# A change to a kernel

A Trainium2 kernel in Tile. Each change is traced through the code before it is run; then its result is given, and at the end why.

## The inputs

From the reference program:

~~~python
D_MODEL = 1024
BATCH = 1
SEQ = 512
DEPTH = 2
DEC_BATCH = 1
DEC_SEQ = 256
PAST_LEN = 128
HEAD_DIM = 64
A_WIDTH = D_MODEL // 2
A_HEADS = A_WIDTH // HEAD_DIM
B_WIDTH = D_MODEL - A_WIDTH
IN_AB = 3 * A_WIDTH + 3 * B_WIDTH
DILATED_BRANCHES = ((128, 1), (512, 4), (2048, 16))
CONV_WIDTH = 3
ROPE_THETA = 500000.0
ROPE_DIM = HEAD_DIM // 4
RWKV_HEAD = 64
RWKV_HEADS = D_MODEL // RWKV_HEAD
DECAY_LORA = 64
AAA_LORA = 64
GATE_LORA = 128
GN_EPS = 64e-5
N_MEM = 256
CA_HEADS = 4
CA_HEAD_DIM = D_MODEL // CA_HEADS
FF_RAW = -(-8 * D_MODEL // 3)
D_FF = -(-FF_RAW // 256) * 256
N_EVEN = (DEPTH + 1) // 2
N_ODD = DEPTH // 2
RMS_EPS = 1e-6
NEG_INF = -1e30
kernel_name = 'hybrid_dilated_conv_rwkv7_encoder'
~~~

The reference program's inputs, by name, type and shape:

~~~text
x_prompt: float32 [1, 512, 1024]
x_sample: float32 [1, 256, 1024]
mem_prompt: float32 [1, 256, 1024]
mem_sample: float32 [1, 256, 1024]
norm_mix: float32 [2, 1024]
norm_cross: float32 [2, 1024]
norm_mem: float32 [2, 1024]
norm_ffn: float32 [2, 1024]
norm_final: float32 [1024]
ab_w_in: float32 [1, 1024, 3072]
ab_w_out: float32 [1, 1024, 1024]
ab_conv: float32 [1, 3, 512]
rw_mu: float32 [1, 6, 1024]
rw_wr: float32 [1, 1024, 1024]
rw_wk: float32 [1, 1024, 1024]
rw_wv: float32 [1, 1024, 1024]
rw_wo: float32 [1, 1024, 1024]
rw_w0: float32 [1, 2, 1024]
rw_w1: float32 [1, 2, 1024, 64]
rw_w2: float32 [1, 2, 64, 1024]
rw_a0: float32 [1, 2, 1024]
rw_a1: float32 [1, 2, 1024, 64]
rw_a2: float32 [1, 2, 64, 1024]
rw_g1: float32 [1, 1024, 128]
rw_g2: float32 [1, 128, 1024]
rw_kk: float32 [1, 1024]
rw_ka: float32 [1, 1024]
rw_rk: float32 [1, 16, 64]
rw_lnx_w: float32 [1, 1024]
rw_lnx_b: float32 [1, 1024]
ca_wq: float32 [2, 1024, 1024]
ca_wkv: float32 [2, 1024, 2048]
ca_wo: float32 [2, 1024, 1024]
ffn_wgu: float32 [2, 1024, 5632]
ffn_wdown: float32 [2, 2816, 1024]
~~~

## The kernel

This version passes the check below. Parts that the changes do not touch are left out, as marked.

~~~python
import copy
import itertools
from contextlib import ExitStack, contextmanager
import concourse.bass as bass
import concourse.tile as tile
from concourse import mybir
from concourse.masks import make_identity
F32 = mybir.dt.float32
F32R = mybir.dt.float32r
I32 = mybir.dt.int32
AF = mybir.ActivationFunctionType
OP = mybir.AluOpType
# ... lines 13 to 16 left out
SP, SS = 512, 256
T = SP + SS
SEQS = ((0, SP), (SP, T))
# ... lines 20 to 28 left out
class Net:
    def __init__(self, ctx, tc, a, xs=None):
# ... lines 31 to 33 left out
        self.cst = pool("cst")
        self.tp = pool("tp", 2)
        self.W, self.seqs = T, SEQS
        self.slots, self.wide = None, False
# ... lines 38 to 44 left out
    def at(self, n):
        f = copy.copy(self)
        f.W, f.seqs = n, ((0, n),)
        return f
    def sm(self, *shape):
# ... lines 50 to 52 left out
        t = self.psm.tile([128, 512], F32, name="sm" if self.psm is not self.pmm else "mm")[:, :n]
# ... lines 54 to 59 left out
    def save_x(self, to, q):
        s0, s1 = SEQS[q]
        for m in range(KT):
            self.nc.sync.dma_start(to[q][m], self.x[m][:, s0:s1])
    def of(self, q):
        s0, s1 = SEQS[q]
        f = self.at(s1 - s0)
        f.x = [x[:, s0:s1] for x in self.x]
        return f
    def normed_of(self, q):
        s0, s1 = SEQS[q]
        xs, rstd = self.normed
        return [(h[:, s0:s1], l[:, s0:s1]) for h, l in xs], rstd[:, s0:s1]
# ... lines 73 to 78 left out
        self.wp = pool("wp", 2)
        self.xsp = pool("xsp")
        self.nrm = pool("nrm")
        self.bigs, self.small = (pool("bigs"), NBIG), small
        self.open_psum()
    def open_psum(self):
        self.pd = ExitStack()
        pool = lambda name, bufs: self.pd.enter_context(self.tc.tile_pool(name=name, bufs=bufs, space=PSUM, reuse_waits="tile"))
        self.pmm = pool("pmm", self.nmm)
        self.psm = pool("psm", 2)
    def close_dense(self):
        self.pd.close()
        self.dn.close()
    @contextmanager
    def phase(self, name="ph"):
        with self.tc.tile_pool(name=name, bufs=1, reuse_waits="tile") as p:
            old, self.ph = getattr(self, "ph", None), p
            yield p
            self.ph = old
    def consts(self):
# ... lines 99 to 105 stand in the diff
        self.par = self.cst.tile([128, n], F32, name="par")
        nc.sync.dma_start(self.par, a["par"])
        self.mu = self.cst.tile([128, 2, 48], F32, name="mu")
        m = self.par[:, self.col["rw_mu"]:self.col["rw_mu"] + 48]
        nc.gpsimd.tensor_scalar(self.mu[:, 0], m, -1.0, 1.0, op0=OP.mult, op1=OP.add)
        nc.gpsimd.tensor_scalar(self.mu[:, 1], m, 0.5, None, op0=OP.mult)
        self.gmu = self.cst.tile([128, 2, 48], F32, name="gmu")
        c = self.col["norm_mix"] + KT
        nc.gpsimd.tensor_mul(self.gmu.rearrange("p a (i m) -> p (a i) m", m=KT), self.mu.rearrange("p a (i m) -> p (a i) m", m=KT),
                             self.par[:, c:c + KT].unsqueeze(1).to_broadcast([128, 12, KT]))
    def p(self, name, i, m):
        c = self.col[name] + i * 8 + m
        return self.par[:, c:c + 1]
    def load_x(self, srcs):
        self.first = {}
        for h in range(0, KT, 2):
            if h in (2, 4):
                self.first[256 * (4 - h)] = next(self.wcols(self.a["ab_w_in"][0], 0, 8, 256 * (4 - h), 128))
            for src, (s0, s1) in zip(srcs, SEQS):
                self.nc.sync.dma_start(self.xt[:, h:h + 2, s0:s1], src[h * 128:(h + 2) * 128, :].rearrange("(k p) t -> p k t", p=128))
    def rsqrt(self, v, n, eps, scale):
        w = self.tp.tile([128, 16], F32, name="rs_w")
        self.nc.vector.tensor_scalar(w[:, :n], v, scale, eps, op0=OP.mult, op1=OP.add)
        return self.rsqrt_of(w, n)
    def rsqrt_of(self, w, n):
        v = self.nc.vector
        y = self.tp.tile([128, 16], F32, name="rs_y")
        t = self.tp.tile([128, 16], F32, name="rs_t")
        b = self.tp.tile([128, 16], I32, name="rs_b")
        v.tensor_single_scalar(b[:, :n], w[:, :n].bitcast(I32), 1, op=OP.arith_shift_right)
        v.tensor_scalar(y[:, :n].bitcast(I32), b[:, :n], -1.0, float(0x5f3759df), op0=OP.mult, op1=OP.add)
        for _ in range(3):
            v.tensor_mul(t[:, :n], y[:, :n], y[:, :n])
            v.scalar_tensor_tensor(t[:, :n], t[:, :n], -0.5, w[:, :n], op0=OP.mult, op1=OP.mult)
            v.scalar_tensor_tensor(y[:, :n], t[:, :n], 1.5, y[:, :n], op0=OP.add, op1=OP.mult)
        return y
    def spread(self, y, n):
# ... lines 143 to 146 left out
        for t0 in range(0, n, 4):
            k = min(4, n - t0)
            ps = self.sm(k * 128)
            for t in range(k):
                nc.tensor.transpose(ps[:, t * 128:(t + 1) * 128], bc[:, t0 + t, :], self.ident)
            self.last = nc.scalar.copy(r[:, t0 * 128:(t0 + k) * 128], ps)
        return r
    def square(self, m, x, acc=None, quick=False):
        nc = self.nc
        if m == 0:
            acc = self.nrm.tile([128, self.W], F32, name="acc", bufs=1)
            nc.scalar.activation(acc, x, AF.Square)
        else:
            sq = self.big("sq")
            nc.scalar.activation(sq, x, AF.Square)
            if quick and m == KT - 1:
                return acc, sq
            nc.gpsimd.tensor_add(acc, acc, sq)
        return acc
    def rstd(self, acc, spread=True):
        nc, n = self.nc, self.W // 128
        ps = self.sm(8)
# ... lines 169 to 175 stand in the diff
    def pair(self, tag="xs", bufs=16):
        if not self.slots:
            pool = self.xsp if tag == "xs" else self.ph
            return [pool.tile([128, self.W], F32R, name=tag, bufs=bufs) for _ in range(2)]
        if self.W > 256:
            return [self.slot(n)[:, :512].bitcast(F32R) for n in "ab"]
        t = self.slot("b").bitcast(F32R)
        return t[:, :256], t[:, 256:512]
    def slot(self, n):
        return self.slots.tile([128, 514], F32, name="f" + n, bufs=8)
    def split(self, src, g=None, tag="xs", bufs=16):
        nc = self.nc
        hi, lo = self.pair(tag, bufs)
        if g is None:
            nc.scalar.copy(hi, src)
            nc.vector.tensor_sub(lo, src, hi.bitcast(F32))
        else:
            nc.scalar.activation(hi, src, AF.Copy, scale=g)
            nc.vector.scalar_tensor_tensor(lo, src, g, hi.bitcast(F32), op0=OP.mult, op1=OP.subtract)
        return hi, lo
    def norm_in(self, name, l):
        out, ps = [], None
        for m in range(KT):
            out.append(self.split(self.x[m], self.p(name, l, m)))
# ... lines 200 to 205 left out
    def wcols(self, w, r0, nk, c0, n, keep=None):
# ... lines 207 to 214 left out
        for g0 in range(c0, c0 + n, W):
            g = min(W, c0 + n - g0)
            raw = self.wp.tile([128, nk, W], F32, name="wraw", bufs=2)
            nc.sync.dma_start(raw[:, :, :g], w[r0:r0 + nk * 128, g0:g0 + g].rearrange("(k p) c -> p k c", p=128))
            for j in range(0, g, cw):
                m = min(cw, g - j)
                hi = self.wp.tile([128, nk, cw], F32R, name="whi", bufs=3)
                lo = self.wp.tile([128, nk, cw], F32R, name="wlo", bufs=3)
                nc.scalar.copy(hi[:, :, :m], raw[:, :, j:j + m])
                nc.vector.tensor_sub(lo[:, :, :m], raw[:, :, j:j + m], hi[:, :, :m].bitcast(F32))
                for i in range(0, m, 128):
                    if keep:
                        nc.sync.dma_start(self.kept((*keep, (g0 + j + i) // 128), nk), lo[:, :, i:i + 128].bitcast(F32))
                    yield [(hi[:, k, i:i + 128], lo[:, k, i:i + 128]) for k in range(nk)]
    def wtiles(self, seq):
        nc = self.nc
        pool = self.slots or self.ph
        def load():
            for parts, nk, *scale in seq:
                for k0 in range(0, nk, 4):
# ... lines 235 to 242 left out
                    lows = scale if scale and len(scale[0].shape) == 3 else ()
                    for f in () if lows else scale:
                        nc.vector.tensor_mul(raw[:, :n], raw[:, :n], f[:, k0:k0 + n].unsqueeze(2).to_broadcast([128, n, 128]))
                    hi = pool.tile([128, 4, 128], F32R, name="thi", bufs=3)
                    lo = pool.tile([128, 4, 128], F32R, name="tlo", bufs=3)
                    nc.scalar.copy(hi[:, :n], raw[:, :n])
                    if lows:
                        nc.sync.dma_start(lo[:, :n].bitcast(F32), lows[0][:, k0:k0 + n])
                    else:
                        (nc.gpsimd if self.slots else nc.vector).tensor_sub(lo[:, :n], raw[:, :n], hi[:, :n].bitcast(F32))
                    yield [(hi[:, k, :], lo[:, k, :]) for k in range(n)]
        it = load()
        cur = next(it, None)
        while cur:
            nxt = next(it, None)
            yield from cur
            cur = nxt
    def abreast(self, ws, xs):
        ps = [self.pmm.tile([128, self.W], F32, name="mm") for _ in ws]
# ... lines 262 to 265 left out
    def mm(self, ps, w, xs, start=True, stop=True):
        for _ in self.mms(ps, w, xs, start, stop):
            pass
    def products(self, ps, pairs):
        for k, (a, b) in enumerate(pairs):
            for j, (u, v) in enumerate(((0, 0), (0, 1), (1, 0))):
                self.nc.tensor.matmul(ps, lhsT=a[u], rhs=b[v], start=k == 0 and j == 0, stop=k == len(pairs) - 1 and j == 2)
    def mms(self, ps, w, xs, start=True, stop=True):
        nc = self.nc
        n = len(xs) if type(xs) is list else KT
        for k in range(n):
            xh, xl = xs[k] if type(xs) is list else next(xs)
            wh, wl = w[k] if type(w) is list else next(w)
            for s0, s1 in self.seqs:
                nc.tensor.matmul(ps[:, s0:s1], lhsT=wh, rhs=xh[:, s0:s1], start=start and k == 0, stop=False)
                nc.tensor.matmul(ps[:, s0:s1], lhsT=wh, rhs=xl[:, s0:s1], start=False, stop=False)
                nc.tensor.matmul(ps[:, s0:s1], lhsT=wl, rhs=xh[:, s0:s1], start=False, stop=stop and k == n - 1)
            if (k + 1) % PIECE[self.W] == 0 and k + 1 < n:
                yield
    def ffn(self, l, given=None, groups=((0, 8), (8, 16), (16, 22)), keep=None, outs=None):
# ... lines 286 to 298 left out
        for h0, h1 in groups:
            hid = []
            for j in range(h0, h1, 2):
# ... lines 302 to 304 left out
                for i in range(2):
# ... lines 306 to 312 left out
                    nc.scalar.activation(th, g, AF.Tanh, scale=0.5)
# ... lines 314 to 318 left out
                    nc.vector.scalar_tensor_tensor(u, pu, 0.5, rstd, op0=OP.mult, op1=OP.mult)
                    nc.vector.tensor_mul(u, u, g)
                    nc.vector.scalar_tensor_tensor(u, th, 1.0, u, op0=OP.add, op1=OP.mult)
                    if keep is None:
                        hid.append(self.split(u, tag="hid"))
                    else:
                        hid.append(self.at(SP).split(u[:, :SP], tag="hid"))
                        f = self.at(SS)
                        f.ph = self.hs
                        keep.append(f.split(u[:, SP:], tag="hs", bufs=2 * (h1 - h0)))
# ... lines 329 to 332 left out
    def ffn_down(self, l, h0, hid, low=None):
        n = len(hid)
        for m, w in enumerate(self.wcols(self.a["ffn_wdown"][l], h0 * 128, n, 0, D, low)):
# ... lines 336 to 338 left out
    def ffn_small(self, l, x, hid, part, h):
# ... lines 340 to 342 left out
        xs, acc = self.norm_in("norm_ffn", l)
        rstd = self.rstd(acc)
        for m in range(KT):
            nc.sync.dma_start(x[m], part[m])
# ... lines 347 to 349 left out
        for h0 in range(h, NH, 4):
            h1 = min(h0 + 4, NH)
            ws += [([gu[:, c:c + 128]], 8, self.lows["gu", c // 128]) for j in range(h0, h1) for c in (j * 128, DFF + j * 128)]
            g0 = max(g for g, _ in LATE if g <= h0)
# ... lines 354 to 356 left out
        for h0 in range(h, NH, 4):
            h1 = min(h0 + 4, NH)
            for j in range(h0, h1):
# ... lines 360 to 372 left out
                hi, lo = hid[j - h0]
# ... lines 374 to 381 left out
    def mem_norm(self):
# ... lines 383 to 398 left out
    def mem_kv(self, l):
        nc, a = self.nc, self.a
        kvd = self.kvd[l]
        hl = []
# ... lines 403 to 408 left out
        for m, w in enumerate(self.wcols(a["ca_wkv"][l], 0, 8, 0, 2 * D)):
            ps = self.pmm.tile([128, self.W], F32, name="mm")
            yield from self.mms(ps, w, hl)
            k = self.big("kv")
            nc.scalar.copy(k, ps)
            if m >= KT:
                p2 = self.sm(4, 128)
                for t in range(4):
                    nc.tensor.transpose(p2[:, t, :], k[:, t * 128:(t + 1) * 128], self.ident)
                k = self.big("kv")
                nc.scalar.copy(k, p2.rearrange("p t c -> p (t c)"))
            nc.sync.dma_start(kvd[m], k)
            yield
    def ca(self, l, kv):
        nc, a = self.nc, self.a
        KV = {}
        def load(h):
            for m in (2 * h, 2 * h + 1):
                for i, n in ((m, "K"), (KT + m, "V")):
                    t = self.at(512).big("kvr")
                    nc.sync.dma_start(t, self.kvd[l][i])
                    hl = [kv.tile([128, 512], F32R, name=n + s, bufs=2 if n == "K" else 3) for s in "hl"]
                    nc.scalar.copy(hl[0], t)
                    nc.gpsimd.tensor_sub(hl[1], t, hl[0].bitcast(F32))
                    KV[n, m] = hl
        wq, = ahead(self.wcols(a["ca_wq"][l], 0, 8, 0, D))
        xs, acc = self.norm_in("norm_cross", l)
        load(0)
        def query(h, st):
            st["q"] = []
            first = self.abreast([next(wq), next(wq)], xs) if h == 0 else None
            for i in range(2):
# ... lines 441 to 445 left out
                st["q"].append(self.split(ps, tag="q", bufs=6))
                yield
        def attend(h, st):
            q = st["q"]
            pT = [self.ph.tile([128, 2, T], F32R, name="pT" + s, bufs=1) for s in "hl"]
            def turn(p, t2):
                p2 = self.psm.tile([128, 2, 2, 128], F32, name="sm")
                for i in range(2):
                    for f in range(2):
                        nc.tensor.transpose(p2[:, f, i, :], p[:, i, f * 128:(f + 1) * 128], self.ident)
                hi, lo = cut(pT, slice(None), slice(t2 * 256, t2 * 256 + 256))
                p2 = p2.rearrange("p f i t -> p f (i t)")
                nc.scalar.copy(hi, p2)
                nc.vector.tensor_sub(lo, p2, hi.bitcast(F32))
            todo = None
            for t2 in range(3):
                s = t2 // 2
                ps = self.psm.tile([128, 2, NMEM], F32, name="sm")
                for i in range(2):
                    t = 2 * t2 + i
                    self.products(ps[:, i], [(cut(q[k], slice(t * 128, t * 128 + 128)),
                                              cut(KV["K", 2 * h + k], slice(s * NMEM, (s + 1) * NMEM))) for k in range(2)])
                mx = self.tp.tile([128, 2], F32, name="mx")
                nc.vector.reduce_max(mx, ps, axis=AX.X, negate=True)
                nc.vector.tensor_mul(mx, mx, r16[:, 2 * t2:2 * t2 + 2])
                p = self.big("p")[:, :2 * NMEM].rearrange("p (i k) -> p i k", k=NMEM)
                den = self.tp.tile([128, 2], F32, name="den")
                for i in range(2):
                    nc.scalar.activation(p[:, i], ps[:, i], AF.Exp, bias=mx[:, i:i + 1], scale=r16[:, 2 * t2 + i:2 * t2 + i + 1],
                                         accum_out=den[:, i:i + 1])
                nc.vector.reciprocal(den, den)
                for i in range(2):
                    nc.vector.tensor_scalar_mul(p[:, i], p[:, i], den[:, i:i + 1])
                if todo:
                    turn(*todo)
                todo = p, t2
                yield
            turn(*todo)
            yield
            st["o"] = []
            for c in range(2):
                ps = self.pmm.tile([128, T], F32, name="mm")
                for s, (s0, s1) in enumerate(SEQS):
                    v = KV["V", 2 * h + c]
                    self.products(ps[:, s0:s1], [(cut(v, slice((2 * s + f) * 128, (2 * s + f + 1) * 128)),
                                                  cut(pT, f, slice(s0, s1))) for f in range(2)])
                st["o"].append(self.split(ps, tag="o", bufs=4))
                yield
        def out(h, st):
            for m, w in enumerate(self.wcols(a["ca_wo"][l], h * 256, 2, 0, D)):
                ps = self.pmm.tile([128, T], F32, name="mm")
                self.mm(ps, w, st["o"])
# ... lines 498 to 500 left out
        st = [{} for _ in range(4)]
        weave((query(0, st[0]), 2))
        r16 = self.tp.tile([128, 8], F32, name="r16")
        nc.vector.tensor_scalar(r16[:, :6], self.rstd(acc, False)[:, :6], 1.0 / 16, None, op0=OP.mult)
        for h in range(4):
            if h < 3:
                load(h + 1)
            dense = itertools.chain(out(h - 1, st[h - 1]) if h else (), query(h + 1, st[h + 1]) if h < 3 else ())
            weave((attend(h, st[h]), 6), (dense, 4 * (h > 0) + 2 * (h < 3)))
        weave((out(3, st[3]), 4))
    def mixer0_tables(self, pool):
        nc, a = self.nc, self.a
        BF, NS = mybir.dt.bfloat16, 896
        self.cnt = pool.tile([128, NS], BF, name="cnt")
        self.mask = pool.tile([128, NS], BF, name="mask")
        H = NS // 4
        ts = [self.at(512).big("tab") for _ in range(3)]
        df, f, g, d, b = [t[:, c:c + H] for t in ts for c in (0, 256)][:5]
        d, b = d.bitcast(I32), b.bitcast(I32)
        for c0 in range(0, NS, H):
            cnt, mask = self.cnt[:, c0:c0 + H], self.mask[:, c0:c0 + H]
            nc.gpsimd.iota(d, pattern=[[1, H]], base=c0 - 384, channel_multiplier=-1)
            nc.vector.tensor_copy(df, d)
            for i, (win, dil) in enumerate(((128, 1), (512, 4), (2048, 16))):
                nc.vector.tensor_scalar(g, df, float(win // 2), None, op0=OP.is_le)
                nc.vector.scalar_tensor_tensor(f, df, float(-(win // 2)), g, op0=OP.is_ge, op1=OP.mult)
                if dil > 1:
                    nc.vector.tensor_single_scalar(b, d, dil - 1, op=OP.bitwise_and)
                    nc.vector.tensor_copy(g, b)
                    nc.vector.scalar_tensor_tensor(f, g, 0.0, f, op0=OP.is_equal, op1=OP.mult)
# ... lines 531 to 534 left out
            nc.vector.tensor_scalar(mask, cnt, 0.0, -1e30, op0=OP.is_equal, op1=OP.mult)
    def mixer0(self):
# ... lines 537 to 539 left out
        xs = [self.split(x, self.p("norm_mix", 0, m)) for m, x in enumerate(self.x)]
        ps = None
# ... lines 542 to 550 left out
        def proj(col, scale=1.0):
            ps = early.pop(col, None) or product(col)
            z = self.big("z")
            nc.vector.scalar_tensor_tensor(z, ps, scale, rstd, op0=OP.mult, op1=OP.mult)
# ... lines 555 to 557 left out
        early[1024] = product(1024, "py", bufs=1)
        def rotary(z):
            r = self.big("r")
            nc.vector.stream_shuffle(r, z, shuf)
            for s0, s1 in SEQS:
                nc.vector.tensor_mul(r[:, s0:s1], r[:, s0:s1], self.rot[1][:, :s1 - s0])
                nc.gpsimd.tensor_mul(z[:, s0:s1], z[:, s0:s1], self.rot[0][:, :s1 - s0])
            nc.vector.tensor_add(z, z, r)
            hi, lo = self.pair("qk", 8)
            nc.scalar.copy(hi, z)
            nc.gpsimd.tensor_sub(lo, z, hi.bitcast(F32))
            return hi, lo
        def keys(p, o):
            o["k"] = rotary(proj(512 + p * 128))
            yield
            o["q"] = rotary(proj(p * 128, 0.125))
            yield
        def values(p, o):
            o["v"] = proj(1024 + p * 128)
            yield
        def turned(o):
            v = o["v"]
            V = o["V"] = [self.ph.tile([128, 6, 128], F32R, name="V" + s, bufs=1) for s in "hl"]
            for h in range(2):
                ps = self.psm.tile([128, 3, 128], F32, name="sm")
                for i in range(3):
                    nc.tensor.transpose(ps[:, i, :], v[:, (3 * h + i) * 128:(3 * h + i + 1) * 128], self.ident)
                hi, lo = cut(V, slice(3 * h, 3 * h + 3))
                nc.scalar.copy(hi, ps)
                nc.vector.tensor_sub(lo, ps, hi.bitcast(F32))
# ... lines 588 to 632 stand in the diff
            yield
            h = proj(2560 + p * 128)
            nc.vector.tensor_mul(u, u, h)
            yield
            yb = proj(1536 + p * 128)
            nc.vector.tensor_scalar_mul(h, u, self.cw(1, p))
            for s0, s1 in SEQS:
                for j, x, y in ((0, 0, 1), (2, 1, 0)):
# ... lines 641 to 647 stand in the diff
            wb = self.wcols(w_out, 512 + p * 128, 1, 0, D)
            for m in range(KT):
                ps = self.pmm.tile([128, T], F32, name="mm")
                self.mm(ps, next(wa), [o["ya"]], stop=False)
                self.mm(ps, next(wb), [o["yb"]], start=False)
                nc.vector.tensor_add(self.x[m], self.x[m], ps)
                if m % 2:
                    yield
        st = [{} for _ in range(4)]
# ... lines 657 to 673 stand in the diff
        return self.par[:, c:c + 1]
    def mixer1_tables(self, c):
        nc = self.nc
        self.tri = c.tile([128, 2, 128], F32, name="tri2")
        with self.tc.tile_pool(name="tri", bufs=1) as t:
            v = t.tile([128, 128], F32, name="cmp")
            nc.gpsimd.iota(v, pattern=[[1, 128]], base=0, channel_multiplier=-1, allow_small_or_imprecise_dtypes=True)
            tri = t.tile([128, 2, 128], F32, name="tri")
            for d in range(2):
                for r in range(2):
                    for q in range(2):
                        strict = q == d
                        nc.vector.tensor_scalar(tri[64 * r:64 * r + 64, d, 64 * q:64 * q + 64],
                                                v[64 * r:64 * r + 64, 64 * q:64 * q + 64],
                                                float(64 * (q - r) + strict), None, op0=OP.is_ge)
# ... lines 689 to 696 left out
        for q in range(4):
            nc.vector.tensor_copy(self.id32[32 * q:32 * q + 32, :], self.ident[32 * q:32 * q + 32, 32 * q:32 * q + 32])
# ... lines 699 to 703 left out
        nc.vector.tensor_scalar(self.ka[:, 0, :], self.par[:, k0:k0 + 8], 0.5, None, op0=OP.mult)
        nc.vector.tensor_scalar(self.ka[:, 1, :], self.par[:, k0:k0 + 8], -0.5, 1.0, op0=OP.mult, op1=OP.add)
        self.half = c.tile([128, 4, 8], F32, name="half")
        for i, nm in enumerate(("rw_w0", "rw_a0")):
            k0 = self.col[nm]
            nc.vector.tensor_scalar(self.half[:, 2 * i:2 * i + 2, :].rearrange("p a b -> p (a b)"),
                                    self.par[:, k0:k0 + 16], 0.5, None, op0=OP.mult)
    def rwkv_in(self, x, save, L):
# ... lines 712 to 720 left out
        def shift(m):
# ... lines 722 to 725 left out
            else:
                z = self.ph.tile([128, n + 2], F32, name=f"xn{m}")
# ... lines 728 to 730 left out
            nc.vector.scalar_tensor_tensor(z[:, 1:n + 1], s, self.p("norm_mix", 1, m), rstd, op0=OP.mult, op1=OP.mult)
            nc.gpsimd.tensor_add(x[m], z[:, 0:n], z[:, 2:n + 2])
        def mixed(i, tag="xs", bufs=16):
            for m in range(KT):
# ... lines 735 to 737 left out
                nc.scalar.activation(t, xn[m][:, 1:n + 1], AF.Copy, scale=self.mu[:, 0, 8 * i + m:8 * i + m + 1])
                nc.vector.scalar_tensor_tensor(t, x[m], self.mu[:, 1, 8 * i + m:8 * i + m + 1], t, op0=OP.mult, op1=OP.add)
                yield self.split(t, tag=tag, bufs=bufs)
        if self.slots:
            nxt, r = [], []
            for _ in self.small_low(x, L, mixed(FULL[0][1]), r, nxt):
                rstd = r[0] if r else None
                yield
            yield from self.small_in(mixed, nxt, save)
# ... lines 747 to 749 left out
        def low(i):
            ps = self.pmm.tile([128, n], F32, name="mm")
            yield from self.mms(ps, lora, mixed(i, "xl", 8))
            t = self.big("pt")
# ... lines 754 to 756 left out
        def full(c, i):
            wcs = self.wcols(a["rw_w" + c][0], 0, 8, 0, D, (c,))
            ps = [(self.pmm.tile([128, n], F32, name="mm"), wc) for wc in itertools.islice(wcs, 3)]
            xs = []
            for m, xm in enumerate(mixed(i)):
                xs.append(xm)
                for t, wc in ps:
                    for _ in self.mms(t, wc[m:m + 1], [xm], m == 0, m == KT - 1):
                        pass
                yield
            for m in range(KT):
                if m < len(ps):
                    t = ps[m][0]
                else:
                    t = self.pmm.tile([128, n], F32, name="mm")
                    yield from self.mms(t, next(wcs), xs)
                z = self.big("pt")
                nc.scalar.copy(z, t)
                nc.sync.dma_start(save[c, m], z)
                yield
        lows = itertools.chain(*[low(i) for i in LOW])
        fulls = [full(c, i) for c, i in FULL]
        p = -(-8 // PIECE[n])
        for _ in take(fulls[0], KT + 3):
            pass
        for _ in take(lows, p):
            pass
        weave((fulls[0], 3 + 5 * p), (lows, 2 * p))
        for g in fulls[1:]:
            yield from g
    def low_end(self, i, to, ps):
        nc = self.nc
        if LOW[i] == "a":
            nc.scalar.copy(to, ps)
        else:
            nc.scalar.activation(to, ps, AF.Tanh, scale=0.5 if LOW[i] == "g" else 1.0)
        if LOW[i] == "g":
            nc.vector.tensor_scalar(to, to, 0.5, 0.5, op0=OP.mult, op1=OP.add)
    def small_low(self, x, L, mix, rstd, nxt):
        nc, n = self.nc, PIECE[self.W]
        xs, sq = [], None
        for m in range(KT):
            xs.append(self.split(x[m]))
# ... lines 800 to 805 left out
        for j, i in enumerate(LOW):
# ... lines 807 to 810 left out
            ps = [self.pmm.tile([128, self.W], F32, name="mm") for _ in range(2)]
            for r in range(0, KT, 4):
                wr = [[next(ws) for _ in range(4)] for _ in ps]
                for k in range(0, 4, n):
# ... lines 815 to 817 left out
                    if j == len(LOW) - 1:
                        nxt += itertools.islice(mix, n)
                    yield
            t, b = L["wag".index(LOW[i])], self.big("pt")
            nc.scalar.copy(t, ps[0])
            nc.scalar.copy(b, ps[1])
            if j == 0:
                rstd.append(self.rstd(sq))
# ... lines 826 to 832 left out
    def small_in(self, mixed, nxt, save):
        nc, a, n = self.nc, self.a, PIECE[self.W]
        for j, (c, i) in enumerate(FULL):
# ... lines 836 to 841 left out
            def out(m, ps):
                z = self.big("pt")
                nc.scalar.copy(z, ps)
                nc.sync.dma_start(save[c, m], z)
            for m in cols:
                ps = self.pmm.tile([128, self.W], F32, name="mm")
                yield from self.mms(ps, ws, xs)
                out(m, ps)
                yield
            pss = [self.pmm.tile([128, self.W], F32, name="mm") for _ in last]
            for r in range(0, KT, 4):
                wr = [[next(ws) for _ in range(4)] for _ in last]
                for k in range(0, 4, n):
                    for m, ps, w4 in zip(last, pss, wr):
                        for q in range(k, k + n):
                            for _ in self.mms(ps, w4[q:q + 1], xs[r + q:r + q + 1], r + q == 0, r + q == KT - 1):
# ... lines 858 to 860 left out
                        if m == last[-1]:
                            nxt += itertools.islice(it, n)
                        yield
    def rwkv_out(self, z, x):
        nc = self.nc
        zs = []
        for s in z:
            t = self.big("zt")
            nc.sync.dma_start(t, s)
            zs.append(self.split(t))
        yield
        for m, w in enumerate(self.wcols(self.a["rw_wo"][0], 0, 8, 0, D)):
            ps = self.pmm.tile([128, self.W], F32, name="mm")
            yield from self.mms(ps, w, zs)
# ... lines 875 to 879 left out
    def rwkv_out_part(self, k0, zs, x):
        for m, w in enumerate(self.wcols(self.a["rw_wo"][0], 128 * k0, len(zs), 0, D)):
            ps = self.pmm.tile([128, self.W], F32, name="mm")
            for _ in self.mms(ps, w, zs):
                pass
            self.nc.vector.tensor_add(x[m], x[m], ps)
    def head_rsqrt(self, sq, eps, scale, clamp, big, pool):
        nc = self.nc
        ps = pool.tile([128, 4, 2], F32, name="e")
# ... lines 889 to 891 left out
        w = self.tp.tile([128, 16], F32, name="rs_w")
        f = ps.rearrange("p t h -> p (t h)")
        if clamp is None:
            nc.vector.tensor_scalar(w[:, :8], f, scale, eps, op0=OP.mult, op1=OP.add)
        else:
            nc.vector.tensor_scalar(w[:, :8], f, clamp, None, op0=OP.max)
        y = self.rsqrt_of(w, 8)
        bc = big("bc2").rearrange("p (t h c) -> p t h c", t=4, h=2)
        nc.scalar.copy(bc, y[:, :8].rearrange("p (t h) -> p t h", h=2).unsqueeze(3).to_broadcast([128, 4, 2, 64]))
        out = pool.tile([128, 512], F32, name="e")
        for t in range(4):
            nc.tensor.transpose(out[:, t * 128:(t + 1) * 128], bc[:, t].rearrange("p h c -> p (h c)"), self.ident)
        return out
    def mixer1_scan(self, L, rkv, zs, bvs, fill):
        nc, a, ph = self.nc, self.a, self.ph
        KAPPA = 0.6065306597126334
        W, NC_ = 512, 8
        units = [(0, [(p, slice(0, 512))]) for p in range(8)]
        units += [(1, [(p, slice(0, 256)), (p + 1, slice(256, 512))]) for p in range(0, 8, 2)]
# ... lines 911 to 914 left out
        t6 = lambda name: ph.tile([128, 8 * 65], F32, name=name, tag="t", bufs=6)[:, :W]
# ... lines 916 to 918 left out
        lohi = [slice(0, 64), slice(64, 128)]
        quart = lambda d, i: slice(64 * d + 32 * i, 64 * d + 32 * i + 32)
        rc = lambda c: slice(W - c.stop, W - c.start)
        X_ = [ph.tile([128, 16, 64], F32, name=f"Xinv{i}") for i in range(2)]
        XL = ph.tile([128, 16, 32], F32, name="XL0")
        for X in X_:
            nc.vector.memset(X, 0.0)
        S_ = [ph.tile([128, 2, 128], F32, name=f"S{i}") for i in range(4)]
# ... lines 927 to 933 left out
        def prep(u, o):
# ... lines 935 to 938 left out
            for n in ("k", "r", "v"):
                io[n] = ph.tile([128, W], F32, name="io" + n, bufs=1)
# ... lines 941 to 943 left out
            w2 = ph.tile([128, 2, 256], F32, name="w2r", bufs=1)
            for i, n in enumerate(("rw_w2", "rw_a2")):
# ... lines 946 to 948 left out
            for p, c in parts:
                nc.scalar.activation(kk[:, c], k[:, c], AF.Copy, scale=self.p("rw_kk", 0, p))
# ... lines 951 to 955 left out
            dec = ph.tile([128, 2 * NC_], F32, name="dec", bufs=3)
            o.update(AR=AR, BK=BK, dec=dec)
            ks = None
            def second(i, d):
                rows = lohi[d]
                th = t6("th")
                ps = wide([(c, w2[rows, i, 128 * j:128 * j + 128]) for j, (p, c) in enumerate(parts)],
                          [Lq[i][rows]] * np_, self.pp)
                for p, c in parts:
                    to = th[:, rc(c)][:, ::-1] if d else th[:, c]
                    nc.scalar.activation(to, ps[:, c], AF.Tanh, scale=0.5, bias=self.half[:, 2 * i + d, p:p + 1])
                return th
            for d in range(2):
                rv = (lambda t: t[:, ::-1]) if d else (lambda t: t)
                sg = second(0, d)
                nc.scalar.activation(sg, sg, AF.Copy, scale=0.5, bias=0.5)
                cu = t6("cu")
                nc.vector.tensor_tensor_scan(cu, self.head0.rearrange("p c t -> p (c t)"), sg, 0.0, OP.mult, OP.add)
                yield
                E = ph.tile([128, NC_ * 65], F32, name="E", tag="t", bufs=6).rearrange("p (c t) -> p c t", c=NC_)
                nc.gpsimd.memset(E[:, :, 0:1], 1.0)
                nc.scalar.activation(E[:, :, 1:65], c8(cu), AF.Exp, scale=-KAPPA)
                Ei = cu
                nc.scalar.activation(Ei, cu, AF.Exp, scale=KAPPA)
                nc.gpsimd.tensor_copy(dec[:, 8 * d:8 * d + 8], E[:, :, 64])
                if d == 0:
                    nkk = kk
                    rn = self.head_rsqrt(sq, 0.0, 1.0, 1e-24, t6, self.pp)
                    nc.vector.scalar_tensor_tensor(nkk, kk, -1.0, rn, op0=OP.mult, op1=OP.mult)
                yield
                bk = ph.tile([128, NC_, 2, 64], F32, name=f"bk{d}", bufs=3 - d)
                ar = ph.tile([128, NC_, 2, 64], F32, name=f"ar{d}", bufs=3 - d)
                AR.append(ar)
# ... lines 989 to 993 left out
                ka = t6("kka")
                nc.vector.scalar_tensor_tensor(ka, th, 1.0, rv(nkk), op0=OP.add, op1=OP.mult)
                nc.vector.scalar_tensor_tensor(bk[:, :, d, :], c8(ka), -0.5, c8(Ei), op0=OP.mult, op1=OP.mult)
                for p, c in parts:
                    to = th[:, rc(c) if d else c]
                    nc.scalar.activation(to, to, AF.Identity, scale=self.ka[:, 0, p:p + 1], bias=self.ka[:, 1, p:p + 1])
                yield
                nc.gpsimd.tensor_mul(th, th, rv(k))
                nc.vector.tensor_mul(bk[:, :, 1 - d, :], c8(th), c8(Ei))
                if d == 0:
                    ks = th
                else:
                    nc.gpsimd.tensor_add(ks, ks, th[:, ::-1])
                BK.append(bk)
                yield
# ... lines 1009 to 1015 stand in the diff
            nc.vector.tensor_mul(bv, wide(rks, [ks[:, c] for _, c in parts], self.pp), v)
            nc.sync.dma_start(bvs[u], bv)
            yield
        def inverse(u, o):
            o["G"] = []
            AR, BK = o["AR"], o["BK"]
            o["X"] = X_[u % 2]
            st = steps[units[u][0]]
            for i in range(NG):
                gt = ph.tile([128, 2, 2, 2, 128], F32, name="G", bufs=7)
                ps = [self.pg.tile([128, 2, 2, 128], F32, name=f"g{h}") for h in range(2)]
                for j in range(2):
                    for d in range(2):
                        c = st[2 * i + j][d]
                        for h in range(2):
# ... lines 1031 to 1034 left out
                o["G"].append(gt)
                for q in range(4):
                    d, f = q // 2, (q % 2) * 32
                    qs = slice(32 * q, 32 * q + 32)
                    nc.scalar.copy(XL[qs, 4 * i:4 * i + 4, :].rearrange("p (s h) i -> p s h i", h=2),
# ... lines 1040 to 1044 left out
            ln = ph.tile([128, 32, 32], F32, name="lane", bufs=1)
            nc.vector.transpose(ln.rearrange("p t (a s) -> p t a s", a=2),
                                XL.rearrange("p u t -> p t u").unsqueeze(2).to_broadcast([128, 32, 2, 16]))
            xr = o["Y"] = ph.tile([128, 16, 32], F32, name="xr", bufs=1)
            nc.vector.transpose(xr.rearrange("p m (a s) -> p m a s", a=2), XL.rearrange("p u (m a) -> p m a u", a=2))
            yield
            t32 = ph.tile([128, 136], F32, name="lt2", bufs=1)
# ... lines 1052 to 1061 left out
            X1 = o["X1"] = ph.tile([128, 16, 32], F32, name="X1", bufs=1)
            nc.vector.transpose(X1, XL)
            yield
            yield from merge(u, o)
        def merge(u, o):
            X1, G, Y = o["X1"], o["G"], o["Y"]
            X = o["X"]
            for q in (1, 3, 0, 2):
                qs, f = slice(32 * q, 32 * q + 32), (q % 2) * 32
                nc.scalar.copy(X[qs, :, f:f + 32], XL[qs])
# ... lines 1072 to 1080 left out
            for d in range(2):
                nc.scalar.copy(Y[quart(d, 1)], ps[quart(d, 1)])
# ... lines 1083 to 1089 left out
            for d in range(2):
                nc.scalar.copy(X[quart(d, 0), :, 32:64], ps[quart(d, 0)])
            yield
        def scan(u, o):
            q, parts = units[u]
            st = steps[q]
            AR, BK, dec, G, X = o["AR"], o["BK"], o["dec"], o["G"], o["X"]
            v2 = ph.tile([128, NC_, 2, 64], F32, name="v2", bufs=1)
            for p, c in parts:
                b = slice(c.start // 64, c.stop // 64)
                v = v2[:, b, 1, :]
                nc.sync.dma_start(v, rkv[q]["v", p].rearrange("p (c t) -> p c t", t=64))
                nc.scalar.copy(v2[:, b, 0, :], v[:, ::-1, ::-1])
            y = o["y"] = tt("y")
            todo = [0]
            def pour():
                todo[0] += rate[2 + u] / 24
                while todo[0] >= 1:
                    todo[0] -= 1
# ... lines 1109 to 1112 left out
            def ahead(i):
                g = st[2 * i:2 * i + 2]
                uv = ph.tile([128, 2, 2, 128], F32, name="uv", bufs=2)
                ps = self.pe.tile([128, 2, 128], F32, name="e")
                for j, s in enumerate(g):
                    nc.tensor.transpose(ps[:, j, :], flat(v2[:, s[0]]), self.ident)
                for d in range(2):
                    nc.scalar.copy(uv[lohi[1 - d], :, d, :], ps[lohi[1 - d]])
                bt = ph.tile([128, 2, 2, 128], F32, name="BT", bufs=2)
                ps = self.pe.tile([128, 2, 2, 128], F32, name="e")
                for j, s in enumerate(g):
                    for d in range(2):
                        nc.tensor.transpose(ps[:, j, d, :], flat(BK[d][:, s[d]]), self.ident)
                nc.scalar.copy(bt, ps)
                return uv, bt
            state, left = {}, {}
            ybank = self.py.tile([128, W], F32, name="y")
# ... lines 1130 to 1132 left out
            for i in range(NG):
                uv, bt = nxt
                for j in range(2):
                    s0, s1, ch, before, after = st[2 * i + j]
                    cd = (s0, s1)
# ... lines 1138 to 1147 left out
                    R = ph.tile([128, 128], F32, name="R", bufs=2)
                    nc.scalar.copy(R, P)
# ... lines 1150 to 1152 left out
                    nc.scalar.copy(uv[lohi[0], j, 0, :], U[lohi[0]])
# ... lines 1154 to 1167 left out
                    ycols = [slice(64 * n, 64 * n + 64) for n in (s0, 7 - s1)]
# ... lines 1169 to 1175 left out
                    if after:
                        state[ch] = S1
                        if after > 1:
                            left[ch] = ph.tile([128, 2, 64], F32, name="Sd", bufs=2)
                            c, w = s0 + 1, 8 + s1 - s0
# ... lines 1181 to 1187 left out
            nc.scalar.copy(y, ybank)
        def tail(u, o):
# ... lines 1190 to 1195 left out
            ps = wide([(slice(0, W), self.blk)], [y], self.pp)
# ... lines 1197 to 1213 left out
        NU = len(units)
        st = [{} for _ in range(NU)]
        part = lambda f, u: f(u, st[u]) if 0 <= u < NU else iter(())
# ... lines 1217 to 1222 left out
        for _ in fill:
# ... lines 1224 to 1250 left out
        yield from f.rwkv_out([zs[0][m] for m in range(KT)], xsave[0])
# ... lines 1252 to 1297 left out
    def ffn_end(self, l, hid, outs):
        nc = self.nc
        ws = list(self.wcols(self.a["ffn_wdown"][l], DFF - 128 * len(hid), len(hid), 0, D))
        for q, (s0, s1) in enumerate(SEQS):
            f = self.of(q)
            hl = [(h[:, s0:s1], l[:, s0:s1]) for h, l in hid]
# ... lines 1304 to 1314 left out
def cut(p, *i):
    return [t[(slice(None), *i)] for t in p]
# ... lines 1317 to 1320 left out
        for _ in range(max(1, int(n))):
            if next(g, True) is not None:
                return
        for _ in range(max(1, int(1 / n))):
            yield
def take(g, n):
    for _ in range(n):
        if next(g, True) is not None:
            return
        yield
def weave(*parts):
    parts = [[s[0] if s else 0, n, g] for g, n, *s in parts]
    while parts:
        q = min(parts, key=lambda q: q[0] / q[1])
        q[0] += 1
        if next(q[2], True) is not None:
            parts.remove(q)
def go(n, xs, ys):
# ... lines 1339 to 1356 left out
    n.hsp = n.tc.tile_pool(name="hs", bufs=1, reuse_waits="tile")
    n.hs, n.hid = n.hsp.__enter__(), []
# ... lines 1359 to 1412 left out
~~~

## The check

Each version is built for the chip and then run in the instruction-level simulator with its race detector on. The run must end, and the outputs must be finite and agree with the reference within bounds. A version can fail by a data race, a semaphore race, a deadlock, NaN or inf, wrong values, a read of memory that it has not written, or a refusal by the build. The simulator fills memory that was never written with NaN and refuses most reads of bytes that still belong to an earlier tile. Tile gives a tile its slot at its first write; tiles of one tag take their slots in the order in which the code first writes them, while other ready work may be reordered; a deadlock over slots is found when the kernel is built.

## Change 1, to the kernel above

~~~diff
--- before.py
+++ after.py
@@ -99,7 +99,7 @@
         nc, a = self.nc, self.a
         self.ident = self.cst.tile([128, 128], F32, name="ident")
         make_identity(nc, self.ident)
-        self.ones = self.cst.tile([128, 128], F32, name="ones")
+        self.ones = self.cst.tile([128, 1], F32, name="ones")
         nc.vector.memset(self.ones, 1.0)
         self.col = param_columns()
         n = sum(VECTORS.values())
@@ -169,7 +169,7 @@
         acc = acc if type(acc) is tuple else (acc,)
         for t in range(n):
             for i, s in enumerate(acc):
-                nc.tensor.matmul(ps[:, t:t + 1], lhsT=s[:, t * 128:(t + 1) * 128], rhs=self.ones[:, 0:1],
+                nc.tensor.matmul(ps[:, t:t + 1], lhsT=s[:, t * 128:(t + 1) * 128], rhs=self.ones,
                                  start=i == 0, stop=i == len(acc) - 1)
         y = self.rsqrt(ps[:, :n], n, RMS_EPS, 1.0 / D)
         return self.spread(y, n) if spread else y
@@ -588,45 +588,57 @@
         def attend(p, o):
             q, k = o["q"], o["k"]
             py = self.pmm.tile([128, T], F32, name="py", bufs=1)
-            def turn(e, pT, hs, s0, t, n):
+            heads = [slice(0, 64), slice(64, 128)]
+            passes = ((0, 0), (0, 1), (1, 0))
+            def turn(h, es, pT, s0, t, n):
+                m = n // 128
                 p2 = self.psm.tile([128, 4, 128], F32, name="sm")
-                for i in range(n // 128):
-                    nc.tensor.transpose(p2[:, i, :], e[:, i * 128:(i + 1) * 128], self.ident)
-                hi, lo = cut(pT, slice(0, n // 128), slice(t % 2 * 128, t % 2 * 128 + 128))
-                nc.scalar.copy(hi, p2[:, :n // 128])
-                nc.vector.tensor_sub(lo, p2[:, :n // 128], hi.bitcast(F32))
-                if t % 2:
+                for i in range(m):
+                    nc.tensor.transpose(p2[:, i, :], es[h][:, i * 128:(i + 1) * 128], self.ident)
+                hi, lo = cut(pT[h], slice(0, m), slice(t % 2 * 128, t % 2 * 128 + 128))
+                nc.scalar.copy(hi, p2[:, :m])
+                nc.vector.tensor_sub(lo, p2[:, :m], hi.bitcast(F32))
+                if h and t % 2:
                     c = s0 + t * 128 - 128
-                    vs = slice(0, hs.stop)
-                    self.products(py[vs, c:c + 256], [(cut(o["V"], s0 // 128 + i, vs), cut(pT, i)) for i in range(n // 128)])
+                    for i in range(m):
+                        for j, (u, v) in enumerate(passes):
+                            for h, hs in enumerate(heads):
+                                nc.tensor.matmul(py[hs, c:c + 256], lhsT=o["V"][u][:, s0 // 128 + i, hs], rhs=pT[h][v][:, i, :],
+                                                 start=i == 0 and j == 0, stop=i == m - 1 and j == 2)
             todo = None
-            for h in (1, 0):
-                hs = slice(64 * h, 64 * h + 64)
-                for s0, s1 in SEQS:
-                    n = s1 - s0
-                    for t in range(n // 128):
-                        if t % 2 == 0:
-                            pT = [self.ph.tile([128, 4, 256], F32R, name="pT" + s, bufs=1) for s in "hl"]
-                        off = 384 - 128 * t
-                        ps = self.psm.tile([128, 512], F32, name="sm")
-                        c = s0 + t * 128
-                        self.products(ps[:, :n], [([a[hs, c:c + 128] for a in q], [a[hs, s0:s1] for a in k])])
+            for s0, s1 in SEQS:
+                n = s1 - s0
+                for t in range(n // 128):
+                    if t % 2 == 0:
+                        pT = [[self.ph.tile([128, 4, 256], F32R, name=f"pT{h}" + s, bufs=1) for s in "hl"] for h in range(2)]
+                    off = 384 - 128 * t
+                    ps = [self.psm.tile([128, 512], F32, name="sm") for _ in heads]
+                    c = s0 + t * 128
+                    for j, (u, v) in enumerate(passes):
+                        for h, hs in enumerate(heads):
+                            nc.tensor.matmul(ps[h][:, :n], lhsT=q[u][hs, c:c + 128], rhs=k[v][hs, s0:s1], start=j == 0, stop=j == 2)
+                    es, mx = [], self.tp.tile([128, 2], F32, name="mx0")
+                    for h in range(2):
                         e = self.at(512).big("e")
-                        mx = self.tp.tile([128, 1], F32, name="mx0")
-                        nc.vector.tensor_tensor_reduce(e[:, :n], ps[:, :n], self.mask[:, off:off + n], -1.0, 3e38,
-                                                       OP.add, OP.min, mx)
-                        nc.scalar.activation(e[:, :n], e[:, :n], AF.Exp, bias=mx, scale=-1.0)
-                        den = self.tp.tile([128, 1], F32, name="den0")
+                        es.append(e)
+                        nc.vector.tensor_tensor_reduce(e[:, :n], ps[h][:, :n], self.mask[:, off:off + n], -1.0, 3e38,
+                                                       OP.add, OP.min, mx[:, h:h + 1])
+                        nc.scalar.activation(e[:, :n], e[:, :n], AF.Exp, bias=mx[:, h:h + 1], scale=-1.0)
+                        if todo:
+                            turn(h, *todo)
+                    yield
+                    den = self.tp.tile([128, 2], F32, name="den0")
+                    for h, e in enumerate(es):
                         nc.vector.tensor_tensor_reduce(e[:, :n], e[:, :n], self.cnt[:, off:off + n], 1.0, 0.0,
-                                                       OP.mult, OP.add, den)
-                        nc.vector.reciprocal(den, den)
-                        nc.vector.tensor_scalar_mul(e[:, :n], e[:, :n], den)
-                        if todo:
-                            turn(*todo)
-                        todo = e, pT, hs, s0, t, n
-                        yield
-            turn(*todo)
-            o["ya"] = self.split(py, tag="y", bufs=6)
+                                                       OP.mult, OP.add, den[:, h:h + 1])
+                    nc.vector.reciprocal(den, den)
+                    for h, e in enumerate(es):
+                        nc.vector.tensor_scalar_mul(e[:, :n], e[:, :n], den[:, h:h + 1])
+                    todo = es, pT, s0, t, n
+                    yield
+            for h in range(2):
+                turn(h, *todo)
+            o["ya"] = self.split(py, tag="y", bufs=4)
             yield
         def conv(p, o):
             u = proj(2048 + p * 128)
@@ -641,7 +653,7 @@
                     to = h[:, s0 + y:s1 - x]
                     nc.vector.scalar_tensor_tensor(to, u[:, s0 + x:s1 - y], self.cw(j, p), to, op0=OP.mult, op1=OP.add)
             nc.vector.tensor_mul(h, h, yb)
-            o["yb"] = self.split(h, tag="y", bufs=6)
+            o["yb"] = self.split(h, tag="y", bufs=4)
             yield
         def out(p, o):
             wa = self.wcols(w_out, p * 128, 1, 0, D)
@@ -657,17 +669,17 @@
         part = lambda f, p: f(p, st[p])
         two = lambda f, p: lump(part(f, p), .5)
         mem_norm, mem = self.at(512).mem_norm(), lump(self.at(512).mem_kv(0), 6)
-        dense = [two(conv, 0), two(keys, 1), two(values, 1), two(conv, 1), two(keys, 2), part(out, 0), two(conv, 2),
-                 two(values, 2), two(keys, 3), two(conv, 3), part(out, 1), two(values, 3), take(mem, 12), part(out, 2), mem]
+        dense = [[two(conv, 0), two(keys, 1), two(values, 1)],
+                 [two(keys, 2), part(out, 0), two(conv, 1), two(values, 2)],
+                 [two(keys, 3), part(out, 1), two(conv, 2), two(values, 3)],
+                 [take(mem, 4), part(out, 2), two(conv, 3), mem]]
         with self.tc.issue_after(self.last.ins):
             self.mixer0_tables(self.m0c)
         weave((part(keys, 0), 2))
         weave((part(values, 0), 1))
-        def attends():
-            for p in range(4):
-                turned(st[p])
-                yield from attend(p, st[p])
-        weave((attends(), 52), (itertools.chain(*dense), 70), (mem_norm, 32, 12))
+        for p, ds in enumerate(dense):
+            turned(st[p])
+            weave((attend(p, st[p]), 13), (itertools.chain(*ds), 4 * len(ds)), *[(take(mem_norm, 5), 8, 3)] * (p in (1, 2)))
         weave((part(out, 3), 4))
     def cw(self, j, p):
         c = self.col["ab_conv"] + 4 * j + p
@@ -1009,7 +1021,7 @@
             nc.gpsimd.tensor_mul(ks, ks, r)
             rks = []
             for p, c in parts:
-                rk = self.tp.tile([128, 128], F32, name="rk")
+                rk = ph.tile([128, 128], F32, name="rk", bufs=2)
                 nc.vector.tensor_scalar_mul(rk, self.blk, self.p("rw_rk", 0, p))
                 rks.append((c, rk))
             bv = t6("bv")
~~~

### Trace

1. The diff, hunk by hunk.
   - `ones` goes from [128,128] to [128,1], in `cst`.
   - `rstd` uses the whole `self.ones` as `rhs`.
   - `attend` runs both heads per tile: two `sm` PSUM tiles at once, four `pT` tags, [128,2] `mx0`/`den0`, and `py` written at `py[hs, c:c+256]` per head.
   - Tag `y` goes from 6 buffers to 4, in `attend` and in `conv`.
   - The dense work is split into four lists, one weave per `p`, and `mem_norm` is taken in two pieces of 5.
   - `rk` moves from `tp` to `ph`, bufs=2.

2. `ones`: `memset` fills [128,1], and the reader takes [128,1] as a moving operand with N=1, the same values as `[:, 0:1]`. No printed line reads more columns. Closed for the printed lines.

3. Scores. `ps = [self.psm.tile(...) for _ in heads]` takes both slots of `psm` (2 buffers, 2 KiB each, one bank each). Matmuls alternate between `q[u][0:64]` into `ps[0]` and `q[u][64:128]` into `ps[1]`. Could two row tiles meet in one bank? The Trainium skill's PSUM page says different row tiles may not access one bank at once. Each head has its own tile and therefore its own bank, and each has its own `start=j == 0`, so no flag clears the other's bits. The old code already read operands at partitions 64..127 with the output at partition 0. Closed by the two separate `sm` tiles.

4. Slots of `psm` against `turn`. Order in a trip: `ps[0]`, `ps[1]`, reduce of `ps[0]`, `turn(0)` with `p2`, reduce of `ps[1]`, `turn(1)` with `p2`. The first `p2` waits for the reduce of `ps[0]`, which waits for the matmuls of head 0, already issued. The second waits for `ps[1]` likewise. No `ps` survives a `yield`, since both reduces precede it. No cycle here.

5. `pT`. First trip, t=0: tiles made, no `todo`. At t=1, `turn(h, ..., t=0)` writes columns 0:128 of `pT[h]`. At t=2 the name is rebound, but `todo` carries the old lists, so `turn(.., t=1)` fills 128:256 and then reads them for `py`. The new tile is first written at t=3 through `turn(.., t=2)`, after the old reads in code order. For SEQS[1], n=256 and m=2, so only i=0,1 are written and read. Last trip: the final `for h in range(2)` covers t=1 of the second sequence. Every read `pT[h][v][:, i, :]` is written; head 0's `turn` precedes head 1's, which issues the products. The inner `h` rebinding comes after all uses of the argument. Closed.

6. `e` buffers. At `e` for head 0 both old `es` are live, so three are live; `turn(0)` frees one before the new `e` for head 1. Formerly two were live. `big` and NBIG are left out, so that count cannot be tested.

7. Statistics: `mx[:, h:h+1]` is written before its `Exp` reads it. Both columns of `den` are written before `reciprocal(den, den)`. Closed.

8. `y` with 4 buffers. `yb0` and `ya0` fill four slots in the first weave. In the second, `out(0)` precedes `conv(1)` in the chain, so the release of `yb0` precedes the write of `yb1`. `ya1` comes at attend's thirteenth step: 6 tiles times 2 yields plus 1. Dense units there are 4+4+6+2=16 with `out(0)` in places 5..8, so it is issued long before. In the last weave `out(2)` precedes `conv(3)`. Closed by the list order.

9. `qk` with 8: `keys(p+1)` takes 4 while `keys(p)` holds 4, and `keys(2)` follows the end of `attend(0)`. Closed.

10. `mem_norm`: two `take(mem_norm, 5)` make at most ten `next` calls, where the former weave exhausted it. Whether ten suffice depends on its left-out body. It stays open.

11. `rk`: at most two parts per unit, so bufs=2 holds both. Growth is 1 KiB in `ph`; the total cannot be formed. Likewise `pT` grows by two more 4 KiB pairs, 8 KiB net of 2×4 KiB, so 16 against 8 KiB, and `y` gives back 2×3 KiB.

12. `py`. Before: `vs = slice(0, hs.stop)` and heads in the order (1, 0). Head 1 wrote `py[0:128]` with all 128 columns of V, then head 0 overwrote `py[0:64]`. No F32R matmul there ever started its output above partition 0. After: `nc.tensor.matmul(py[hs, c:c + 256], lhsT=o["V"][u][:, ..., hs], rhs=pT[h][v][:, i, :], ...)`; for h=1 it starts at partition 64 with M=64.

13. Bits first. `py` is 3072 bytes, two banks. Head 0 touches quadrants 0 and 1, head 1 quadrants 2 and 3. By the quadrant rule their interleaved `start` flags are independent, and c=0 finishes before c=256 starts in bank 0. Column tiles may share a bank. So the sums would be right if the instruction is accepted.

14. Is it accepted? V and `pT` are `F32R`. The Trainium skill's PSUM page says that float32r matmuls force `col_grp=0xf`, all four column groups; its TensorE page says that an output starting at partition 64 selects column tile 64. An instruction carrying all four column groups spans 128 columns from 0 and cannot also be placed at column tile 64. The former full-width detour, with the zero-based `vs` and the reversed head order, has exactly the form needed to avoid such an output. Row slices at 64 are a different matter, since they alter `row_grp` only.

15. Is there a printed F32R matmul with a nonzero output partition elsewhere? `mms`, `products` in `ca` and `abreast` all write from partition 0. The outputs read at `quart(d, 1)` in `merge` come from plain F32 tiles such as `X1` and `G`. Nothing printed shows the new form as legal. The skill does not quote a builder message for it, so refusal is inferred from the forced column groups.

16. Weighing. Scores, `pT`, `y` and the statistics hold. The open points are the left-out count of `mem_norm`, the `e` slots and the total space of step 11. The most definite conflict is the float32r product into `py[64:128]`, present on every schedule and met when the instruction is built. The forecast is a refusal by the build; if that output is allowed, the printed lines otherwise give the right values.

Verdict before the run: the build refuses it (chance of passing: 30 in 100).

### Result

The version deadlocked.

~~~text
DeadlockException: Deadlock detected!
Tile wraw_3121 (needed by I-3122, InstDMACopy from kernel.py::218) is waiting for a slot of tag 'wraw' (without tag= or offset=, a tile's tag is its name) of pool 'wp' (bufs=2); all of that tag's slots are held by wraw_3083, wraw_3109.
Tile whi_3111 (needed by I-3113, InstTensorCopy from kernel.py::223) is waiting for a slot of tag 'whi' (without tag= or offset=, a tile's tag is its name) of pool 'wp' (bufs=3); all of that tag's slots are held by whi_2984, whi_3022, whi_3085.
Tile xs_2936 (needed by I-2938, InstActivation from kernel.py::193) is waiting for a slot of tag 'xs' (without tag= or offset=, a tile's tag is its name) of pool 'xsp' (bufs=16); all of that tag's slots are held by xs_189, xs_190, xs_193, xs_194, xs_197, xs_198, xs_201, xs_202, xs_205, xs_206, xs_209, xs_210, xs_213, xs_214, xs_217, xs_218.
Tile mst_2958 (needed by I-2959, InstDMACopy from kernel.py::405) is waiting for a slot of tag 't' of pool 'bigs' (bufs=4); all of that tag's slots are held by mst_2934, mst_2940, mst_2946, mst_2952.
If the tiles on a line above must be live at the same time, raise bufs= for their tag or give some of them another tag.
  line 1421, in kernel: with tile.TileContext(nc, schedule_with_timeline_sim=True) as tc, ExitStack() as ctx:
~~~

## Trying a fix

All 16 `xs` slots are held by `xs_189` to `xs_218`, the eight hi/lo pairs that `mixer0` splits and every `proj` reads. `xs_2936` waits for one; it likely belongs to `mem_kv`, whose left-out lines load `mst`. Four `mst` tiles then fill tag `t`. The change's last list puts `take(mem, 4)` before `two(conv, 3)`, whose three `proj` calls are the last readers of the pairs. `mem` waits for readers that queue behind it; the stalled weight columns in `wraw` and `whi` likely belong to that queue. Formerly every projection preceded `take(mem, 12)`. A repair must issue `conv(3)` before any step of `mem`. `out(2)` should still precede `conv(3)`, because `y` has four buffers. Reordering this list meets both; no other printed list starts `mem` early.

~~~diff
--- before.py
+++ after.py
@@ -673,5 +673,5 @@
                  [two(keys, 2), part(out, 0), two(conv, 1), two(values, 2)],
                  [two(keys, 3), part(out, 1), two(conv, 2), two(values, 3)],
-                 [take(mem, 4), part(out, 2), two(conv, 3), mem]]
+                 [part(out, 2), two(conv, 3), take(mem, 4), mem]]
         with self.tc.issue_after(self.last.ins):
             self.mixer0_tables(self.m0c)
~~~

With `out(2)` and `conv(3)` first, the 16 `xs` slots can drain before `mem` asks for them, and `out(2)` frees the four `y` tiles before `yb` is written. The list keeps four entries, so the weave's count stays 16. Still open are the ten steps of `mem_norm` and the F32R output at partition 64, which the deadlock may have hidden. The order itself looks sound. Chance of passing: 73 in 100.

The patched version was refused by the build.

~~~text
DOES NOT COMPILE: (Matmult: I-771)Source Kernel "kernel:"File "kernel.py",line 606 [INTERNAL_ERROR] [NCC_IXCG864] ISA check failed
 6# 0x000055E9C6B8359B in bin/walrus_driver
[cut]
~~~

### A second try, on top of the first

The run shows the first fault gone: the build passed scheduling with no deadlock, and a second fault that it hid now shows. NCC_IXCG864 refuses a `Matmult` from line 606, the `nc.tensor.matmul(py[hs, c:c + 256], ...)` in `turn`; the backtrace is cut and names no field. This is the form that steps 12 and 14 of the trace single out: an F32R product that, for head 1, starts at partition 64 with 64 columns. A repair can start every such output at partition 0 while the heads stay paired per tile. Head 1 can first write `py[0:128]` from all 128 columns of V, then head 0 overwrites `py[0:64]`, as the passing kernel did. The score products also slice at 64, but only in their operands, and need no change.

~~~diff
--- before.py
+++ after.py
@@ -601,9 +601,7 @@
                 if h and t % 2:
                     c = s0 + t * 128 - 128
-                    for i in range(m):
-                        for j, (u, v) in enumerate(passes):
-                            for h, hs in enumerate(heads):
-                                nc.tensor.matmul(py[hs, c:c + 256], lhsT=o["V"][u][:, s0 // 128 + i, hs], rhs=pT[h][v][:, i, :],
-                                                 start=i == 0 and j == 0, stop=i == m - 1 and j == 2)
+                    for h in (1, 0):
+                        vs = slice(0, heads[h].stop)
+                        self.products(py[vs, c:c + 256], [(cut(o["V"], s0 // 128 + i, vs), cut(pT[h], i)) for i in range(m)])
             todo = None
             for s0, s1 in SEQS:
~~~

Each `py` product now has a shape that the passing kernel already built. Head 0's `start` clears bits only after head 1's group has ended, and overwrites exactly columns `c:c + 256` of partitions 0 to 63; earlier columns keep their finished data. No tile or slot is added. What remains is a further refusal behind the cut message, and whether ten steps finish `mem_norm`. The first seems unlikely, the second is open. Chance of passing: 80 in 100.

The patched version passed the check.

The run confirms both mends together: the reordered list lifts the deadlock, and `py` outputs that start at partition 0 pass the ISA check; the patched version was not run on a chip. For the check the patch cures both faults. It gives up `mem` steps ahead of `out(2)` and `conv(3)`, and the pairing of the heads in the `py` products, not in the scores. No hunk of the change was tested alone. The first try says that a repair must issue `conv(3)` before any step of `mem`; that is one repair, and the message names two others, more `bufs=` or another tag, which were not tried.

## Why change 1 failed

Tiles of one tag get slots in the order in which the code first writes them, as the check states, so a tile placed before the last readers of the slot that it needs can deadlock when those readers wait behind it. Here they likely do so through the weight columns in `wraw` and `whi`. The old list avoided this by placing every projection before `take(mem, 12)`.

The second rule rests on the build's refusal and the run without that output: an F32R product with 64 columns and an output at partition 64 is not accepted here. The forced column groups of step 14 are a likely reason, since the message names no field. `vs = slice(0, hs.stop)` protected the old code.

On a chip. The build stops while the instructions are being ordered, so no program exists and nothing reaches a chip.

The trace in hindsight. Step 8 is right about tag `y` but left something out. It quoted the order of the last weave only as "`out(2)` precedes `conv(3)`" and closed tag `y`, passing over the `take(mem, 4)` at the head of that list. No step counted `xs`. Printed were `bufs=16` in `pair`, the eight pairs of `mixer0`, the pairs `mem_kv` multiplies with `self.mms(ps, w, hl)`, and a removed list in which `mem` followed every projection. That the pairs of `mem_kv` take `xs` slots stands in left-out lines; the message and the reordered list that lifts the deadlock bear it out.

Steps 14 and 16 were right that the build refuses the output at partition 64, but that was the second fault. Scheduling comes first and stopped on the deadlock; the refusal showed only once that was gone. Step 16 is wrong that the printed lines otherwise give the right values: with that output allowed, the version would still deadlock.

Step 10 left the ten steps of `mem_norm` open; the patched version keeps them and passes.

Step 11 speaks of two more `pT` pairs; it is one more pair, two tiles of 4 KiB, so 8 KiB to 16 KiB stands.

To carry over. When a change moves work earlier in the code's order, check whether it needs slots that are released only by later reads, and whether those reads wait behind it. A deadlock found while instructions are ordered can hide a refusal that the build gives later, so judge each suspect form on its own.
